# A change to a kernel

A Trainium2 kernel in raw Bass. Each change is traced through the code before it is run; then its result is given, and at the end why.

## The inputs

From the reference program:

~~~python
D_MODEL = 1024
BATCH = 1
SEQ = 256
DEPTH = 2
CTX_LEN = 256
GRID_W = 64
HEAD_DIM = 64
MIX_W = D_MODEL
A_HEADS = D_MODEL // (4 * HEAD_DIM)
A_DK = HEAD_DIM // 2
A_DV = HEAD_DIM
A_W = A_HEADS * HEAD_DIM
B_HEADS = 3 * D_MODEL // (8 * HEAD_DIM)
B_KV_HEADS = 2
B_W = B_HEADS * HEAD_DIM
B_KV_W = B_KV_HEADS * HEAD_DIM
C_HEADS = 3 * D_MODEL // (8 * HEAD_DIM)
C_W = C_HEADS * HEAD_DIM
WIN_H = 8
WIN_W = 16
Q_BLOCK = 128
ROPE_THETA = 10000.0
EPS = 1e-6
SPLIT_SIZES = (A_W, A_W, A_W, A_W, B_W, B_KV_W, B_KV_W, B_W, C_W, C_W, C_W, C_W)
IN_W = sum(SPLIT_SIZES)
N_MIXERS = 2
RMS_EPS = 1e-6
LN_EPS = 1e-5
GMLP_EXPAND = 2
GMLP_WIDTH = GMLP_EXPAND * D_MODEL
GMLP_CHUNK = 128
GMLP_GROUPS = 8
GMLP_GROUP_WIDTH = GMLP_WIDTH // GMLP_GROUPS
HEADS_PER_GROUP = D_MODEL // HEAD_DIM
DILATED_GROUPS = ((128, 1), (512, 4), (2048, 16))
N_DIL_GROUPS = len(DILATED_GROUPS)
ATTN_WIDTH = HEADS_PER_GROUP * HEAD_DIM
ATTN_BLOCK = 128
N_A_LAYERS = (DEPTH + 1) // 2
def setup_inputs(seed=0):
    out = dict(first_inputs(seed))
    for name, value in second_inputs(seed + 1).items():
        if name != "x":
            out[name + "_2"] = value
    return out
def setup_inputs(seed=0):
    import zlib
    import numpy as np
    out = dict(_drawn_inputs(seed))
    spreads = {}
    factors = {'norm_g': 4.282,
     'b_ada': 4.317,
     'diff_q_norm': 8.0,
     'diff_k_norm': 8.0,
     'lambda_q1': 5.256,
     'lambda_k1': 7.892,
     'lambda_q2': 8.0,
     'lambda_k2': 8.0,
     'diff_subln': 6.096,
     'gqa_q_norm': 8.0,
     'gqa_k_norm': 8.0,
     'nat_q_norm': 8.0,
     'nat_k_norm': 8.0,
     'nat_rpb': 8.0,
     'a_ln_b_2': 30.265,
     'norm_post_2': 4.885,
     'a_ln_g_2': 8.0,
     'a_b_s_2': 4.253}
    for name, (base, spread) in spreads.items():
        noise = np.random.default_rng([zlib.crc32(name.encode()), seed]).standard_normal(out[name].shape)
        drawn = base * np.exp(spread * noise) if base else spread * noise
        out[name] = jnp.asarray(drawn.astype(out[name].dtype))
    for name, factor in factors.items():
        out[name] = (out[name] * factor).astype(out[name].dtype)
    return out
~~~

## The kernel

This version passes the check below. Parts that the changes do not touch are left out, as marked.

~~~python
import math
from contextlib import ExitStack
import numpy as np
import concourse.bass as bass
from concourse import mybir
F32 = mybir.dt.float32
F32R = mybir.dt.float32r
ALU = mybir.AluOpType
ACT = mybir.ActivationFunctionType
AX = mybir.AxisListType.X
P = 128
D = 1024
SEQ = 256
KT = D // P
NC = 512
HD = 64
A_HEADS, B_HEADS, B_KV, C_HEADS = 4, 6, 2, 6
EPS = 1e-6
LN_EPS = 1e-5
NEG = -1e30
# ... lines 21 to 27 stand in the diff
DIL = 3
DIL_HEADS = D // HD
RAW = 3
SPLIT = 4
X_TILES, CTX_TILES = (0, 1), (2, 3)
# ... lines 33 to 38 left out
DIN_COLS = [2 * i for i in range(9)] + [18, 19] + [2 * i + 1 for i in range(9)]
GIN_COLS = [4, 5, 6, 7, 0, 1, 2, 3, 8, 9, 10, 11]
BEFORE = {"out0": "in0", "in1": "out0", "out1": "in1", "gin": "out1", "gout": "gin", "din": "gout", "dout": "din"}
def tiles_of(ph):
    return ALL_TILES if ph in ("in0", "out0", "in1") else X_TILES
# ... lines 44 to 49 left out
PIECES = (ada_pieces(0, range(4)) + pieces_of("in0") + ada_pieces(0, (4, 5)) + ada_pieces(1, range(6)) + pieces_of("out0") + pieces_of("in1")
          + pieces_of("out1") + pieces_of("gin") + pieces_of("gout") + pieces_of("din") + pieces_of("dout"))
PIECE_AT = {p: n for n, p in enumerate(PIECES)}
# ... lines 53 to 55 left out
SCORE_BANKS, TURN_BANK, OUT_BANK = (4, 5), 6, 7
# ... lines 57 to 64 left out
CHUNK_VALUES = {1: (0, 256, 0), 3: (0, 128, 256), 5: (256, 256, 384), 6: (0, 128, 640)}
CHUNK_GATES = {1: (256, 256, 0), 3: (128, 384, 256), 6: (128, 384, 640)}
# ... lines 67 to 70 left out
    lo, w = columns_of(ph, c, tt)
    if ph == "in1" and tt in CTX_TILES:
        need = {0: (256, 512), 1: (0, 256), 2: (384, 512), 3: (0, 128), 4: (384, 512), 5: (0, 512), 6: (0, 128)}[c]
        lo, hi = need
# ... lines 75 to 86 left out
    return {p: i for i, p in enumerate(slots)}
def fill_of(layer):
# ... lines 89 to 95 stand in the diff
    else:
        first = 24
    tts = ALL_TILES if layer == 0 else X_TILES
    for i, tt in enumerate(tts):
# ... lines 100 to 105 left out
    def __init__(self, sem, name, known, step=1):
        self.sem, self.name, self.known, self.step, self.value, self.found = sem, name, known, step, 0, {}
    def at(self, key):
        assert key not in self.found, (self.name, key)
        self.value += self.step
        self.found[key] = self.value
        return self.sem, self.step
    def seen(self, key):
        if self.known is None:
            return self.sem, self.step
        return self.sem, self.known[self.name][key]
def first_then_second_block(nc, a, out, known):
    counts = {}
    with ExitStack() as ctx:
        def sb(name, shape, dt=F32):
            return ctx.enter_context(nc.sbuf_tensor(name, shape, dt))
        def sem(name, step=1):
            counts[name] = Count(ctx.enter_context(nc.semaphore(name)), name, known, step)
            return counts[name]
        banks = [ctx.enter_context(nc.psum_tensor(f"bank{i}", [P, 512], F32)) for i in range(8)]
        raw = sb("raw", [P, RAW, 2, NC])
# ... lines 127 to 132 left out
        stage = sb("stage", [P, STAGE_W])
        ident = sb("ident", [P, P])
        gains = sb("gains", [P, 2, 384])
# ... lines 136 to 144 stand in the diff
        def region(at, shape):
# ... lines 146 to 153 left out
        ada_gate = region(16640, (3, D))
# ... lines 155 to 164 left out
        dil_mask = x[:, 3, 0:768].rearrange("p (g k) -> p g k", g=DIL)
# ... lines 166 to 189 stand in the diff
        def ss_of(s, n):
# ... lines 191 to 193 left out
        def tab(tt, q, which, at, d):
            at += ((tt * 2 + q) * 2 + which) * 96
# ... lines 196 to 209 stand in the diff
        h_hi_made, h_lo_made = sem("h_hi_made"), sem("h_lo_made")
        projected = sem("projected")
        head_sq, head_sum, head_rstd = sem("head_sq"), sem("head_sum"), sem("head_rstd")
        head_scaled, rope_a, rope_b = sem("head_scaled"), sem("rope_a"), sem("rope_b")
        heads_made, heads_turned = sem("heads_made"), sem("heads_turned")
# ... lines 215 to 218 left out
        probs_turned, pT_a, pT_v = sem("probs_turned"), sem("pT_a"), sem("pT_v")
        attended, recips, y_made = sem("attended"), sem("recips"), sem("y_made")
# ... lines 221 to 228 left out
        def take(eng, bank, *use):
            if bank in last_in_bank:
                eng.wait_ge(*freed(last_in_bank[bank]))
            last_in_bank[bank] = use
            bank_for[use] = bank
            return banks[bank]
        def bank_of(*use):
            return banks[bank_for[use]]
        def freed(use):
# ... lines 238 to 247 left out
            if kind == "spatial":
                return gated.seen(rest)
            if kind == "ws":
# ... lines 251 to 260 stand in the diff
                return pT_a.seen(rest[0])
            if kind == "out":
# ... lines 263 to 269 left out
        def dil_by_vector(i, part):
            return i % 2 == 1 and part == 0
# ... lines 272 to 303 left out
        prob_at = {}
        for layer in range(2):
            n = 0
            for u in units_of(layer):
                for m in range(2 if u[2] == "A" else 1):
# ... lines 309 to 315 stand in the diff
        def rope_product(eng, to, source, off, pitch, w, d, table):
            h = d // 2
            turned = bass.AP(source, off + h, [[pitch, P], [d, w // d], [-h, 2], [1, h]])
            return eng.tensor_tensor(to.rearrange("p (n a h) -> p n a h", a=2, h=h), turned,
                                     table.rearrange("p (a h) -> p a h", a=2).unsqueeze(1).broadcast_to([P, w // d, 2, h]),
                                     ALU.mult)
# ... lines 322 to 339 left out
        def prob_free(layer, n):
            u, m = prob_user(layer, n)
            return weighed.seen(u) if m else probs_turned.seen(u)
# ... lines 343 to 366 left out
        def _(sp):
            sp.dma_start(rows[0:8, :], a["c"].rearrange("b (k p) -> (b k) p", p=P)).then_inc(*start_loads["rows"].at(0))
            sp.dma_start(rows[8:16, :], a["c_ctx"].rearrange("(k p) -> k p", p=P)).then_inc(*start_loads["rows"].at(1))
# ... lines 370 to 375 stand in the diff
                    if was[0].startswith("ada"):
                        sp.wait_ge(*ada_used.seen(was))
                    else:
# ... lines 379 to 396 stand in the diff
            o = out[0].rearrange("(t p) d -> t p d", p=P)
            for tt in X_TILES:
                sp.wait_ge(*added.seen(("dout", 1, tt)))
# ... lines 400 to 402 left out
        def _(pe):
            ring = [0]
            def ada_piece(layer, j, pair):
                name = f"ada{layer}"
# ... lines 407 to 434 stand in the diff
                    bank = take(pe, 6 + half, "norm", ph, tt, half)
                    for i in range(4):
                        kt = half * 4 + i
                        mm = pe.transpose(bank[:, i * P:(i + 1) * P], xn[tt % 2][:, kt * P:(kt + 1) * P], ident[:, :])
# ... lines 439 to 512 left out
            def attention1(layer):
# ... lines 514 to 518 left out
                def score(u, i):
# ... lines 520 to 526 left out
                    for m in range(2 if kind == "A" else 1):
# ... lines 528 to 538 left out
                        mm = pe.matmul(bank[:, k0:512], qkT[base:base + d, tq, qt * P:(qt + 1) * P],
                                       qkT[base:base + d, tk, k0:512], start=True, stop=True)
                        mm.then_inc(*scores.at((u, m)))
# ... lines 542 to 548 stand in the diff
                    mm.then_inc(*probs_turned.at(u))
                def attend(i):
                    u = units[i]
                    _, qt, kind, h = u
                    if h == 0 and qt == 0:
                        c = {"A": 1, "B": 3, "C": 6}[kind]
# ... lines 555 to 561 stand in the diff
                        mm = pe.matmul(bank[:, 0:HD], pT[i % 2][:, j * P:(j + 1) * P],
                                       vals[:, j, vcol:vcol + HD], start=(j == kt0), stop=(j == 3))
                    mm.then_inc(*attended.at(u))
                def step(i):
                    if i == 0:
                        score(units[0], 0)
                    if i + 1 < len(units):
                        score(units[i + 1], i)
# ... lines 570 to 580 stand in the diff
                                for qt in (ALL_TILES if layer == 0 else X_TILES):
# ... lines 582 to 585 left out
            def attention2():
                solo = len(steps_beside("din"))
                units = [(qt, h) for h in range(DIL_HEADS) for qt in X_TILES]
                def score(i):
# ... lines 590 to 603 left out
                    mm.then_inc(*scores.at(("dil", i)))
                def turn(i):
# ... lines 606 to 614 stand in the diff
                    if h in (0, DIL_HEADS // 2) and qt == 0:
                        for c in ([8, 5, 2] if h == 0 else [19, 16, 13]):
                            for tt in X_TILES:
# ... lines 618 to 624 stand in the diff
                        mm = pe.matmul(bank[:, 0:HD], pT2[i % 2][:, t * P:(t + 1) * P],
                                       dvals[:, kt, g, h * HD:(h + 1) * HD], start=(t == 0), stop=(t == n - 1))
                    mm.then_inc(*attended.at(("dil", i)))
                def step(i):
                    if i == 0:
# ... lines 630 to 656 stand in the diff
                for u in units_of(layer)[-2:]:
# ... lines 658 to 698 left out
        def _(act):
# ... lines 700 to 809 left out
            def attention1(layer):
# ... lines 811 to 813 left out
                def expo(u):
                    _, qt, kind, h = u
                    k0 = 0 if qt in X_TILES else 256
                    for m in range(2 if kind == "A" else 1):
                        n = n_use[0]
                        n_use[0] += 1
                        bank = bank_of("score", layer, n)
# ... lines 821 to 829 stand in the diff
                                           bias=nm_col(u, m), accum_out=zc[0])
                            act.activation(probs[slot][:, 256:512], bank[:, 256:512], ACT.Exp, bias=nm_col(u, m),
# ... lines 832 to 835 left out
                def keep_turned(i):
                    u = units[i]
                    k0 = 0 if u[1] in X_TILES else 256
                    act.wait_ge(*probs_turned.seen(u))
                    if i >= 2:
                        act.wait_ge(*attended.seen(units[i - 2]))
                    act.activation(pT[i % 2][:, k0:512], bank_of("pT", u)[:, k0:512], ACT.Copy).then_inc(*pT_a.at(u))
                def diff_squares(i):
                    u = units[i]
                    if u[2] == "A":
                        key = (layer, u[1], u[3])
                        act.wait_ge(*attended.seen(u))
# ... lines 848 to 864 stand in the diff
                        if task[0] == "split":
                            split_until(SPLIT_AT[(f"out{layer}", 0, 0)] + task[1] + 1)
                return step, len(steps_beside(f"in{layer}")), len(units)
            def project_with(ph, process, attention):
# ... lines 869 to 875 stand in the diff
            act.activation(cvec[:, :, 1], cols[:, 8:16], ACT.Silu).then_inc(*setup_a.at("cvec"))
            for tt in ALL_TILES:
                act.wait_ge(*start_loads["x" if tt in X_TILES else "ctx"].seen(0))
# ... lines 879 to 942 left out
            def process_din(ph, c):
                col = DIN_COLS[c]
                for tt in X_TILES:
# ... lines 946 to 952 left out
                    else:
                        act.activation(dvals[:, tt, col // 6, (col % 2) * NC:(col % 2 + 1) * NC], src, ACT.Copy) \
                            .then_inc(*values_kept.at(u))
# ... lines 956 to 962 stand in the diff
                    if dil_by_vector(i, part):
                        continue
                    act.wait_ge(*probs_turned.seen(("dil", i, part)))
                    if i >= 2:
                        act.wait_ge(*attended.seen(("dil", i - 2)))
                    lo, n = (512, 256) if part else (0, 384)
                    act.activation(pT2[i % 2][:, lo:lo + n], bank_of("dpT", i, part)[:, 0:n], ACT.Copy).then_inc(*pT_a.at(("dil", i, part)))
# ... lines 970 to 979 stand in the diff
                    y_part("dout", tt, q)
            project("dout", process_post)
# ... lines 982 to 993 stand in the diff
            pool.dma_start(win_mask[:, :], a["window"]).then_inc(*start_loads["mask"].at(0))
# ... lines 995 to 1012 left out
                        dst = bass.AP(a["bias"].tensor, (layer * C_HEADS + h) * RPB_LINES * GRID_W * BIAS_W + 1,
                                      [[GRID_W * BIAS_W, RPB_LINES], [BIAS_W + 1, GRID_W], [1, RPB_W]])
# ... lines 1015 to 1055 left out
            def process_in(ph, c):
                for tt in tiles_of(ph):
# ... lines 1058 to 1063 left out
                    s = tt % 2
                    pool.wait_ge(*head_sum.seen(u))
# ... lines 1066 to 1073 stand in the diff
                for qt in (ALL_TILES if layer == 0 else X_TILES):
                    pool.wait_ge(*y_made.seen((layer, qt, "A", A_HEADS - 1)))
# ... lines 1076 to 1136 left out
        def _(dve):
            at = [0]
            def split_until(n):
                for i in range(at[0], min(n, len(SPLITS))):
                    p = SPLITS[i]
                    dve.wait_ge(*weights_hi.seen(p))
# ... lines 1143 to 1173 stand in the diff
                dve.wait_ge(*rstd.seen((ph, tt)))
# ... lines 1175 to 1219 left out
            def process_in(ph, c):
# ... lines 1221 to 1237 left out
                def finish(tt):
# ... lines 1239 to 1244 left out
                    for col, w_, _, name, q in CHUNK_HEADS[c]:
# ... lines 1246 to 1251 left out
                        ins = dve.tensor_tensor(t, t, g.unsqueeze(1).broadcast_to([P, k[1] // d, d]), ALU.mult)
                    if rope:
# ... lines 1254 to 1260 stand in the diff
                    if k < len(tts):
# ... lines 1262 to 1277 left out
            def attention1(layer):
                units = units_of(layer)
                fill = fill_of(layer)
                def unit_max(u):
                    _, qt, kind, h = u
                    k0 = 0 if qt in X_TILES else 256
                    for m in range(2 if kind == "A" else 1):
                        n = prob_at[(u, m)]
                        bank = bank_of("score", layer, n)
                        dve.wait_ge(*scores.seen((u, m)))
                        if kind == "C" and qt in X_TILES:
# ... lines 1289 to 1298 stand in the diff
                def weigh(u):
                    _, qt, kind, h = u
                    k0 = 0 if qt in X_TILES else 256
                    n = prob_at[(u, 0)]
                    rz = sm(RZ + n % 8)
                    if kind == "A":
                        z0 = z_col(u, 0)[0]
                        dve.wait_ge(*exps.seen((layer, n + 1)))
                        dve.reciprocal(sm(RZ + n % 8, 2), sm(Z + 2 * (n % 4), 4).rearrange("p (m z) -> p m z", z=2)[:, :, 0]) \
                            .then_inc(*recips.at((u, "both")))
# ... lines 1309 to 1315 stand in the diff
                        dve.tensor_tensor(z_col(u, 0)[0], z_col(u, 0)[0], z_col(u, 0)[1], ALU.add).then_inc(*weighed.at(u))
# ... lines 1317 to 1321 left out
                def output(u):
                    _, qt, kind, h = u
                    dve.wait_ge(*attended.seen(u))
                    if kind == "A":
                        dve.wait_ge(*diff_sum.seen((layer, qt, h)))
                    dve.wait_ge(*recips.seen(u))
                    col = {"A": 0, "B": 256, "C": 640}[kind] + h * HD
                    g = gate[:, qt, col:col + HD]
                    dve.scalar_tensor_tensor(g, bank_of("out", u)[:, 0:HD], sm(RZ + prob_at[(u, 0)] % 8), g, ALU.mult, ALU.mult) \
                        .then_inc(*y_made.at(u))
# ... lines 1332 to 1349 stand in the diff
                        if task[0] == "split":
                            split_until(SPLIT_AT[(f"out{layer}", 0, 0)] + task[1] + 1)
                return step, len(steps_beside(f"in{layer}")), len(units)
            def project_with(ph, process, attention):
# ... lines 1354 to 1363 stand in the diff
                    ins = dve.tensor_tensor_reduce(st(5120 + 32 * (2 * layer + i), 32), lam[:, 2 * i, layer, :], lam[:, 2 * i + 1, layer, :],
# ... lines 1365 to 1374 left out
            for layer in range(2):
# ... lines 1376 to 1378 left out
                dve.wait_ge(*setup_v.seen(("lam", layer)))
                dve.tensor_scalar(sm(NLAM + layer), sm(NLAM + layer), -lam_init, None, ALU.add).then_inc(*setup_v.at(("nlam", layer)))
# ... lines 1381 to 1387 stand in the diff
            project_with("in0", process_in, attention1(0))
# ... lines 1389 to 1447 left out
            def process_din(ph, c):
                for tt in X_TILES:
# ... lines 1450 to 1464 left out
                    rope_product(dve, swapped[tt], bank, 0, 512, NC, HD, tabs[:, t + HD:t + 2 * HD]).then_inc(*dil_rope.at(u))
            def dil_max(i):
# ... lines 1467 to 1476 stand in the diff
                                             mask, -1.0, -NEG, ALU.add, ALU.min, sm(DNM + i % 4)).then_inc(*row_max.at(("dil", i)))
# ... lines 1478 to 1483 left out
            def dil_step(i):
                if i == 0:
# ... lines 1486 to 1492 stand in the diff
                    dve.reciprocal(sm(DRZ + j % 4), sm(DZ + j % 4)).then_inc(*recips.at(("dil", j)))
                    dve.wait_ge(*recips.seen(("dil", j)))
                    dve.wait_ge(*attended.seen(("dil", j)))
# ... lines 1496 to 1506 stand in the diff
                    y_part("dout", tt, q)
# ... lines 1508 to 1515 left out
    row, col = (t // GRID_W).astype(np.float32), (t % GRID_W).astype(np.float32)
# ... lines 1517 to 1535 left out
    dil = [np.where((rel >= 0) & (rel % r == 0) & (rel <= w), 0.0, NEG) for w, r in ((128, 1), (512, 4), (2048, 16))]
# ... lines 1537 to 1545 left out
        a["bias"] = nc.dram_tensor("bias", (2 * C_HEADS * RPB_LINES, GRID_W, BIAS_W), F32).ap()
# ... lines 1547 to 1552 left out
~~~

## The check

Each version is built for the chip and then run in the instruction-level simulator with its race detector on. The run must end, and the outputs must be finite and agree with the reference within bounds. A version can fail by a data race, a semaphore race, a deadlock, NaN or inf, wrong values, a read of memory that it has not written, or a refusal by the build. The simulator fills memory that was never written with NaN and refuses most reads of bytes that still belong to an earlier tile.

## Change 1, to the kernel above

~~~diff
--- before.py
+++ after.py
@@ -21,7 +21,8 @@
 GRID_W, WIN_H, WIN_W = 64, 8, 16
 RPB_W = 2 * WIN_W - 1
 BIAS_W = GRID_W + 2 * WIN_W
-STAGE_W = 6208
+ROWS = 56 + 2 * 24
+STAGE_W = 6144
 RPB_LINES = 7
 GMLP = 2 * D
 GROUPS = 8
@@ -89,7 +90,7 @@
     first = len(steps_beside(f"in{layer}"))
     tasks = {}
     if layer == 0:
-        todo = [("ada", la, j, pair) for la, js in ((0, (4, 5)), (1, range(6))) for j in js for pair in range(5)]
+        todo = [("ada", la, j, pair) for la, js in ((0, (4, 5)), (1, range(6))) for j in js for pair in range(5 if j >= 4 else 4)]
         for i, t in enumerate(todo):
             tasks[first + i] = t
         first += len(todo)
@@ -136,9 +137,9 @@
         base_tab = sb("base_tab", [P, 2, 3, 48])
         tabs = sb("tabs", [P, 2 * 2 * 2 * 96])
         win_mask = sb("win_mask", [P, GRID_W])
-        cols = sb("cols", [P, 56])
+        cols = sb("cols", [P, ROWS])
         cvec = sb("cvec", [P, KT, 2])
-        sel = sb("sel", [3, 2, P])
+        ones = sb("ones", [P, P])
         ada_cols = sb("ada_cols", [P, 16, 2])
         a_scale = sb("a_scale", [P, KT, 2])
         small = sb("small", [P, 240])
@@ -166,24 +167,24 @@
         def st(at, n):
             return stage[:, at:at + n]
         heads = [st(512 * i, 512) for i in range(4)]
-        swapped = [st(2048 + 512 * i, 512) for i in range(2)]
-        sq = st(3072, 512)
-        probs = [st(3584 + 512 * i, 512) for i in range(3)]
+        swapped = [st(2048, 512), st(2560, 512)]
+        sq = st(2560, 512)
+        probs = [st(3072 + 512 * i, 512) for i in range(4)]
         pT = [st(5120 + 512 * i, 512) for i in range(2)]
-        diff_junk = st(6144, 64)
-        probs2 = [st(3072 + 768 * i, 768) for i in range(2)]
+        probs2 = [st(3072, 768), st(3840, 768), gains[:, :, :].rearrange("p l c -> p (l c)")]
         pT2 = [st(4608 + 768 * i, 768) for i in range(2)]
         xn = [st(1024 * i, 1024) for i in range(2)]
         vt = [st(2048 + 1024 * i, 1024) for i in range(2)]
         junk = st(4096, 512)
         silu_z = [st(2048 + 512 * i, 512) for i in range(4)]
         out_part = [st(0, 512), st(512, 512)]
-        ada_row = [st(2048, 512), st(2560, 512)]
-        rows = stage[0:56, 4608:4608 + P]
+        diagonal = [st(2048, 512), st(2560, 512)]
+        rows = stage[0:ROWS, 4608:4608 + P]
         far = stage[0:2 * C_HEADS * RPB_LINES, 4736:4736 + BIAS_W]
         lam = st(4832, 256).rearrange("p (f l d) -> p f l d", f=4, l=2)
         SS, RS, NM, Z, RZ, NM1 = 0, 8, 12, 16, 224, 24
         DIFF_SS, DIFF_RS, LN_MV, LN_RS, POST_SS, POST_SUM, POST_RS = 32, 48, 64, 68, 70, 74, 76
+        GATE_COLS = 232
         DNM, DZ, DRZ, HEAD_SS, HEAD_RS, LAM_SUM, LAM_EXP, NLAM, POWER, STATS = 80, 84, 88, 96, 128, 160, 164, 168, 170, 172
         def sm(col, n=1):
             return small[:, col:col + n]
@@ -196,14 +197,15 @@
             return tabs[:, at:at + d]
         landed = [sem(f"landed{i}", 16) for i in range(RAW)]
         start_loads = {n: sem(f"loaded_{n}", 16) for n in (
-            "rows", "x", "ctx", "tab", "mask", "gains", "lambdas", "b_ada0", "b_ada1", "bias", "ln", "ws",
+            "rows", "x", "ctx", "tab", "mask", "gains", "lambdas", "bias", "ln", "ws",
             "post", "dil_tab", "dil_mask")}
         stored = sem("stored", 16)
         bias_out = sem("bias_out", 16)
         setup_v, setup_p, setup_a, setup_t = sem("setup_v"), sem("setup_p"), sem("setup_a"), sem("setup_t")
         weights_hi, weights_lo, piece_used = sem("weights_hi"), sem("weights_lo"), sem("piece_used")
         ada_used = sem("ada_used")
-        ada_row_kept, ada_post, ada_kept = sem("ada_row_kept"), sem("ada_post"), sem("ada_kept")
+        ada_kept, gate_cols_kept, diagonals = sem("ada_kept"), sem("gate_cols_kept"), sem("diagonals")
+        gate_spread, gate_kept = sem("gate_spread"), sem("gate_kept")
         ada_scale_made = sem("ada_scale_made")
         squares, rstd, normed = sem("squares"), sem("rstd"), sem("normed")
         tpose, scaled_v, scaled_a = sem("tpose"), sem("scaled_v"), sem("scaled_a")
@@ -251,10 +253,10 @@
                 return setup_a.seen("ws_turned" + str(rest[0]))
             if kind == "rows":
                 return setup_v.seen("cols")
-            if kind == "row":
-                return ada_row_kept.seen(rest)
-            if kind == "col":
+            if kind == "ada":
                 return ada_kept.seen(rest)
+            if kind == "spread":
+                return gate_kept.seen(rest)
             if kind == "score":
                 return exps.seen(rest)
             if kind == "pT":
@@ -309,7 +311,7 @@
                     prob_at[(u, m)] = n
                     n += 1
         def prob_slot(layer, u, m):
-            return prob_at[(u, m)] % 3
+            return prob_at[(u, m)] % 4
         def dil_score_place(i, g):
             nk = (i % 2 + 1) * P
             return (g * nk, 0) if nk == P or g < 2 else (0, 1)
@@ -370,6 +372,7 @@
             sp.dma_start(rows[16:32, :], a["norm_g"].rearrange("l (k p) -> (l k) p", p=P)).then_inc(*start_loads["rows"].at(2))
             sp.dma_start(rows[32:48, :], a["norm_pre_2"].rearrange("l (k p) -> (l k) p", p=P)).then_inc(*start_loads["rows"].at(3))
             sp.dma_start(rows[48:56, :], a["a_b_s_2"][0]).then_inc(*start_loads["rows"].at(4))
+            sp.dma_start(rows[56:ROWS, :], a["b_ada"].rearrange("l (k p) -> (l k) p", p=P)).then_inc(*start_loads["rows"].at(5))
             for n, p in enumerate(PIECES):
                 if n >= RAW:
                     was = PIECES[n - RAW]
@@ -379,18 +382,6 @@
                         sp.wait_ge(*weights_hi.seen(was))
                         sp.wait_ge(*weights_lo.seen(was))
                 sp.dma_start(raw[:, n % RAW, :, :], weight_source(p)).then_inc(*landed[n % RAW].at(p))
-                if p[0].startswith("ada") and p[2] == 3:
-                    layer, j = int(p[0][3]), p[1]
-                    g = layer * 6 + j
-                    if g >= 2:
-                        was = (f"ada{(g - 2) // 6}", (g - 2) % 6)
-                        if was != ("ada0", 3) and was != ("ada0", 2):
-                            sp.wait_ge(*ada_post.seen(was))
-                        else:
-                            sp.wait_ge(*projected.seen(("in0", 6, 3)))
-                            sp.wait_ge(*heads_turned.seen(("in0", 5, 3)))
-                    sp.dma_start(ada_row[g % 2][2:3, :], a["b_ada"][layer:layer + 1, j * NC:(j + 1) * NC]) \
-                        .then_inc(*start_loads[f"b_ada{g % 2}"].at(g))
                 if n == 2:
                     sp.dma_start(x[:, 0:2, :], a["x"][0].rearrange("(t p) d -> p t d", p=P)).then_inc(*start_loads["x"].at(0))
                     sp.dma_start(x[:, 2:4, :], a["ctx"][0].rearrange("(t p) d -> p t d", p=P)).then_inc(*start_loads["ctx"].at(0))
@@ -407,28 +398,20 @@
                 p = (name, j, pair)
                 pe.wait_ge(*landed[PIECE_AT[p] % RAW].seen(p))
                 if pair == 0:
-                    take(pe, 3, "row", name, j)
+                    take(pe, 3, "ada", name, j)
+                bank = bank_of("ada", name, j)
                 for k in range(2):
                     kt = pair * 2 + k
-                    mm = pe.matmul(banks[3][0:2, :], cvec[:, kt, :], raw[:, PIECE_AT[p] % RAW, k, :],
-                                   start=(kt == 0), stop=(kt == KT - 1))
+                    for i in range(4):
+                        mm = pe.matmul(bank[:, 2 * i:2 * i + 2], raw[:, PIECE_AT[p] % RAW, k, i * P:(i + 1) * P], cvec[:, kt, :],
+                                       start=(kt == 0 and i == 0), stop=(kt == KT - 1 and i == 3))
                 mm.then_inc(*ada_used.at(p))
-            def ada_post_step(layer, j):
+            def spread_gates(layer, j):
                 name = f"ada{layer}"
-                g = layer * 6 + j
-                pe.wait_ge(*start_loads[f"b_ada{g % 2}"].seen(g))
-                row = ada_row[g % 2]
-                if j < 4:
-                    bank = take(pe, 3, "col", name, j)
-                    for i in range(4):
-                        mm = pe.matmul(bank[:, 2 * i:2 * i + 2], row[0:3, i * P:(i + 1) * P], sel[0:3, :, 0],
-                                       start=(i == 0), stop=(i == 3))
-                    mm.then_inc(*ada_post.at((name, j)))
-                else:
-                    for who in range(2 if layer == 0 else 1):
-                        key = (name, j, "x") if who == 0 and layer == 0 else (name, j)
-                        bank = take(pe, 3, "col", *key)
-                        pe.matmul(bank[:, :], sel[0:3, who, :], row[0:3, :], start=True, stop=True).then_inc(*ada_post.at(key))
+                for who in range(2 if layer == 0 else 1):
+                    pe.wait_ge(*diagonals.seen((name, j, who)))
+                    bank = take(pe, 3, "spread", name, j, who)
+                    pe.matmul(bank[:, :], ones[:, :], diagonal[who], start=True, stop=True).then_inc(*gate_spread.at((name, j, who)))
             def norm_turns(ph, tt):
                 pe.wait_ge(*normed.seen((ph, tt)))
                 for half in range(2):
@@ -542,7 +525,7 @@
                 def turn(i):
                     u = units[i]
                     pe.wait_ge(*(weighed.seen(u) if u[2] == "A" else exps.seen((layer, prob_at[(u, 0)]))))
-                    bank = take(pe, TURN_BANK if i < solo or i % 2 else 0, "pT", u)
+                    bank = take(pe, TURN_BANK if i + 1 < solo or i % 2 else 0, "pT", u)
                     kt0 = 0 if u[1] in X_TILES else 2
                     for j in range(kt0, 4):
                         mm = pe.transpose(bank[:, j * P:(j + 1) * P], probs[prob_slot(layer, u, 0)][:, j * P:(j + 1) * P], ident[:, :])
@@ -555,7 +538,7 @@
                         for tt in ALL_TILES:
                             pe.wait_ge(*values_kept.seen((ph, c, tt)))
                     pe.wait_ge(*pT_a.seen(u))
-                    bank = take(pe, OUT_BANK if i + 1 < solo or i % 2 else 1, "out", u)
+                    bank = take(pe, OUT_BANK if i + 2 < solo or i % 2 else 1, "out", u)
                     vcol = h * HD if kind == "A" else 256 + (h // 3) * HD if kind == "B" else 384 + h * HD
                     kt0 = 0 if qt in X_TILES else 2
                     for j in range(kt0, 4):
@@ -570,11 +553,11 @@
                     for task in fill.get(i, ()):
                         if task[0] == "ada":
                             _, la, j, pair = task
-                            ada_piece(la, j, pair) if pair < 4 else ada_post_step(la, j)
-                    if i >= 1:
-                        attend(i - 1)
-                    if i < len(units):
-                        turn(i)
+                            ada_piece(la, j, pair) if pair < 4 else spread_gates(la, j)
+                    if 0 <= i - 1 < len(units):
+                        turn(i - 1)
+                    if i >= 2:
+                        attend(i - 2)
                     for task in fill.get(i, ()):
                         if task[0] == "y":
                             if task[1] == 0:
@@ -606,9 +589,9 @@
                     n = DIL * (i % 2 + 1)
                     pe.wait_ge(*exps.seen(("dil", i)))
                     for part, lo in enumerate(range(0, n, 4)):
-                        bank = take(pe, TURN_BANK if i < solo or (i + part) % 2 else 0, "dpT", i, part)
+                        bank = take(pe, TURN_BANK if i + 1 < solo or (i + part) % 2 else 0, "dpT", i, part)
                         for t in range(lo, min(lo + 4, n)):
-                            mm = pe.transpose(bank[:, (t - lo) * P:(t - lo + 1) * P], probs2[i % 2][:, t * P:(t + 1) * P], ident[:, :])
+                            mm = pe.transpose(bank[:, (t - lo) * P:(t - lo + 1) * P], probs2[i % 3][:, t * P:(t + 1) * P], ident[:, :])
                         mm.then_inc(*probs_turned.at(("dil", i, part)))
                 def attend(i):
                     qt, h = units[i]
@@ -618,7 +601,7 @@
                                 pe.wait_ge(*values_kept.seen(("din", c, tt)))
                     for part in range(qt + 1):
                         pe.wait_ge(*freed(("dpT", i, part)))
-                    bank = take(pe, OUT_BANK if i + 1 < solo or i % 2 else 1, "dout", i)
+                    bank = take(pe, OUT_BANK if i + 2 < solo or i % 2 else 1, "dout", i)
                     n = DIL * (qt + 1)
                     for t in range(n):
                         g, kt = t // (qt + 1), t % (qt + 1)
@@ -630,27 +613,26 @@
                         score(0)
                     if i + 1 < len(units):
                         score(i + 1)
-                    if i >= 1:
-                        attend(i - 1)
-                    if i < len(units):
-                        turn(i)
+                    if 0 <= i - 1 < len(units):
+                        turn(i - 1)
+                    if i >= 2:
+                        attend(i - 2)
                 return step, solo, len(units)
             def project_with(ph, attention):
                 step, solo, units = attention
                 slots = steps_beside(ph)
                 project(ph, None, lambda p: step(slots[p]) if p in slots else None)
-                for i in range(solo, units + 1):
+                for i in range(solo, units + 2):
                     step(i)
             pe.wait_ge(*setup_p.seen("ident"))
-            pe.wait_ge(*start_loads["rows"].seen(4))
+            pe.wait_ge(*start_loads["rows"].seen(5))
             bank = take(pe, 6, "rows")
-            pe.transpose(bank[:, 0:56], rows[:, :], ident[0:56, 0:56]).then_inc(*setup_t.at("rows"))
+            pe.transpose(bank[:, 0:ROWS], rows[:, :], ident[0:ROWS, 0:ROWS]).then_inc(*setup_t.at("rows"))
             pe.wait_ge(*setup_a.seen("cvec"))
-            pe.wait_ge(*setup_p.seen("sel"))
+            pe.wait_ge(*setup_p.seen("ones"))
             for j in range(4):
                 for pair in range(4):
                     ada_piece(0, j, pair)
-                ada_post_step(0, j)
             project_with("in0", attention1(0))
             for layer in range(2):
                 ph = f"out{layer}"
@@ -821,9 +803,8 @@
                         slot = prob_slot(layer, u, m)
                         zc = z_col(u, m)
                         act.wait_ge(*row_max.seen((u, m)))
-                        if n >= 3:
-                            act.wait_ge(*prob_free(layer, n - 3))
                         if n >= 4:
+                            act.wait_ge(*prob_free(layer, n - 4))
                             act.wait_ge(*recips.seen(prob_user(layer, n - 4)[0]))
                         if kind == "C" and qt in X_TILES:
                             act.activation(probs[slot][:, 0:256], probs[slot][:, 0:256], ACT.Exp, scale=-1.0,
@@ -848,17 +829,17 @@
                         act.wait_ge(*recips.seen(u))
                         if i:
                             act.wait_ge(*diff_sum.seen((layer, units[i - 1][1], units[i - 1][3])))
-                        act.activation(diff_junk, bank_of("out", u)[:, 0:HD], ACT.Square, scale=sm(RZ + prob_at[(u, 0)] % 8),
+                        act.activation(bank_of("out", u)[:, HD:2 * HD], bank_of("out", u)[:, 0:HD], ACT.Square, scale=sm(RZ + prob_at[(u, 0)] % 8),
                                        accum_out=sm(DIFF_SS + 4 * u[1] + u[3])).then_inc(*diff_sum.at(key))
                 def step(i):
                     if i == 0:
                         expo(units[0])
+                    if 0 <= i - 1 < len(units):
+                        keep_turned(i - 1)
                     if i + 1 < len(units):
                         expo(units[i + 1])
-                    if i < len(units):
-                        keep_turned(i)
-                    if i >= 1:
-                        diff_squares(i - 1)
+                    if i >= 2:
+                        diff_squares(i - 2)
                     for task in fill.get(i, ()):
                         if task[0] == "y":
                             y_part(f"out{layer}", task[1], 0)
@@ -869,7 +850,7 @@
                 step, solo, units = attention
                 slots = steps_beside(ph)
                 project(ph, process, lambda p: step(slots[p]) if p in slots else None)
-                for i in range(solo, units + 1):
+                for i in range(solo, units + 2):
                     step(i)
             act.wait_ge(*setup_v.seen("cols"))
             act.activation(cvec[:, :, 0], cols[:, 0:8], ACT.Silu)
@@ -956,7 +937,7 @@
             def dil_exp(i):
                 n = DIL * P * (i % 2 + 1)
                 act.wait_ge(*row_max.seen(("dil", i)))
-                act.activation(probs2[i % 2][:, 0:n], probs2[i % 2][:, 0:n], ACT.Exp, scale=-1.0,
+                act.activation(probs2[i % 3][:, 0:n], probs2[i % 3][:, 0:n], ACT.Exp, scale=-1.0,
                                bias=sm(DNM + i % 4), accum_out=sm(DZ + i % 4)).then_inc(*exps.at(("dil", i)))
             def dil_keep(i):
                 for part in range(i % 2 + 1):
@@ -970,10 +951,10 @@
             def dil_step(i):
                 if i == 0:
                     dil_exp(0)
+                if 0 <= i - 1 < 32:
+                    dil_keep(i - 1)
                 if i < 31:
                     dil_exp(i + 1)
-                if i < 32:
-                    dil_keep(i)
             project_with("din", process_din, (dil_step, len(steps_beside("din")), 32))
             for tt in X_TILES:
                 for q in range(2):
@@ -982,12 +963,10 @@
         @block.gpsimd
         def _(pool):
             pool.memset(ident[:, :], 0.0).then_inc(*setup_p.at("zero"))
-            pool.memset(sel[:, :, :], 1.0).then_inc(*setup_p.at("ones"))
-            pool.wait_ge(*setup_p.seen("ones"))
+            pool.memset(ones[:, :], 1.0).then_inc(*setup_p.at("ones"))
+            pool.wait_ge(*setup_p.seen("zero"))
             pool.affine_select(out=ident[:, :], in_=ident[:, :], compare_op=ALU.not_equal, fill=1.0, base=0,
                                pattern=[[-1, P]], channel_multiplier=1).then_inc(*setup_p.at("ident"))
-            pool.affine_select(out=sel[:, :, :], in_=sel[:, :, :], compare_op=ALU.not_equal, fill=0.0, base=-1,
-                               pattern=[[1, 2], [0, P]], channel_multiplier=1).then_inc(*setup_p.at("sel"))
             pool.memset(sm(POWER), -0.5).then_inc(*setup_p.at("power"))
             half = sm(POWER)
             pool.dma_start(base_tab[:, :, :, :], a["rope_1"].rearrange("(t p) a d -> p t a d", p=P)).then_inc(*start_loads["tab"].at(0))
@@ -1066,8 +1045,10 @@
                     power(rs_of(s, n), ss_of(s, n), n, 1.0 / d, EPS, head_rstd, u)
                     if c in (0, 2) and tt in X_TILES:
                         pool.wait_ge(*head_scaled.seen(u))
+                        if tt == 1:
+                            pool.wait_ge(*heads_made.seen((ph, c, 0)))
                         for col, w, d, name, q in CHUNK_HEADS[c]:
-                            ins = rope_product(pool, swapped[s][:, col:col + w], stage, 512 * tt + col, STAGE_W, w, d,
+                            ins = rope_product(pool, swapped[0][:, col:col + w], stage, 512 * tt + col, STAGE_W, w, d,
                                                tab(tt, q, 1, 0 if name == "A" else 32, d))
                         ins.then_inc(*rope_b.at(u))
             def diff_norm(layer):
@@ -1143,31 +1124,31 @@
                     dve.tensor_tensor(w_lo[:, i % SPLIT, :, :], raw[:, PIECE_AT[p] % RAW, :, :],
                                       w_hi[:, i % SPLIT, :, :].bitcast(F32), ALU.subtract).then_inc(*weights_lo.at(p))
                 at[0] = max(at[0], n)
-            def ada_row_step(layer, j):
-                name, g = f"ada{layer}", layer * 6 + j
-                dve.wait_ge(*ada_used.seen((name, j, 3)))
-                if g >= 2:
-                    dve.wait_ge(*ada_post.seen((f"ada{(g - 2) // 6}", (g - 2) % 6)))
-                if g == 4:
-                    dve.wait_ge(*heads_made.seen(("in0", 5, 3)))
-                dve.tensor_copy(ada_row[g % 2][0:2, :], banks[3][0:2, :]).then_inc(*ada_row_kept.at((name, j)))
             def ada_keep_step(layer, j):
                 name = f"ada{layer}"
-                if j < 4:
-                    dve.wait_ge(*ada_post.seen((name, j)))
-                    dve.tensor_copy(ada_cols[:, 4 * j:4 * j + 4, :], banks[3][:, 0:8].rearrange("p (k w) -> p k w", w=2)) \
-                        .then_inc(*ada_kept.at((name, j)))
-                    if j == 3:
-                        dve.wait_ge(*ada_kept.seen((name, j)))
-                        g = cols[:, 16 + 8 * layer:24 + 8 * layer].unsqueeze(2).broadcast_to([P, KT, 2])
-                        dve.scalar_tensor_tensor(a_scale[:, :, :], ada_cols[:, 8:16, :], 1.0, g, ALU.add, ALU.mult) \
-                            .then_inc(*ada_scale_made.at(f"in{layer}"))
-                else:
+                dve.wait_ge(*ada_used.seen((name, j, 3)))
+                to = ada_cols[:, 4 * j:4 * j + 4, :] if j < 4 else sm(GATE_COLS, 8).rearrange("p (k w) -> p k w", w=2)
+                b = 56 + 24 * layer + 4 * j
+                dve.tensor_tensor(to, bank_of("ada", name, j)[:, 0:8].rearrange("p (k w) -> p k w", w=2),
+                                  cols[:, b:b + 4].unsqueeze(2).broadcast_to([P, 4, 2]), ALU.add).then_inc(*ada_kept.at((name, j)))
+                dve.wait_ge(*ada_kept.seen((name, j)))
+                if j == 3:
+                    g = cols[:, 16 + 8 * layer:24 + 8 * layer].unsqueeze(2).broadcast_to([P, KT, 2])
+                    dve.scalar_tensor_tensor(a_scale[:, :, :], ada_cols[:, 8:16, :], 1.0, g, ALU.add, ALU.mult) \
+                        .then_inc(*ada_scale_made.at(f"in{layer}"))
+                if j >= 4:
+                    if (layer, j) == (0, 4):
+                        dve.wait_ge(*heads_made.seen(("in0", 5, 3)))
                     for who in range(2 if layer == 0 else 1):
-                        key = (name, j, "x") if who == 0 and layer == 0 else (name, j)
-                        dve.wait_ge(*ada_post.seen(key))
-                        dve.tensor_copy(ada_gate[:, 2 * layer + who, (j - 4) * NC:(j - 3) * NC], banks[3][:, :]) \
-                            .then_inc(*ada_kept.at(key))
+                        for i in range(4):
+                            ins = dve.tensor_scalar(diagonal[who][:, i * P:(i + 1) * P], ident[:, :], sm(GATE_COLS + 2 * i + who), None, ALU.mult)
+                        ins.then_inc(*diagonals.at((name, j, who)))
+            def gate_keep_step(layer, j):
+                for who in range(2 if layer == 0 else 1):
+                    key = (f"ada{layer}", j, who)
+                    dve.wait_ge(*gate_spread.seen(key))
+                    dve.tensor_copy(ada_gate[:, 2 * layer + who, (j - 4) * NC:(j - 3) * NC], bank_of("spread", *key)[:, :]) \
+                        .then_inc(*gate_kept.at(key))
             def normalise(ph, tt):
                 if tt == 0 and ph in BEFORE:
                     dve.wait_ge(*added.seen((BEFORE[ph], 1, tiles_of(BEFORE[ph])[-1])))
@@ -1254,7 +1235,7 @@
                         ins.then_inc(*rope_a.at(u))
                         dve.wait_ge(*rope_a.seen(u))
                         t = heads[tt][:, lo:lo + w]
-                        ins = dve.tensor_tensor(t, t, swapped[tt % 2][:, lo:lo + w], ALU.add)
+                        ins = dve.tensor_tensor(t, t, swapped[0][:, lo:lo + w], ALU.add)
                     ins.then_inc(*heads_made.at(u))
                 tts = tiles_of(ph)
                 for k in range(len(tts) + 2):
@@ -1289,10 +1270,10 @@
                             dve.tensor_reduce(sm(NM1 + n % 4), bank[:, 256:512], AX, ALU.max, negate=True).then_inc(*row_max.at((u, "ctx")))
                             dve.wait_ge(*row_max.seen((u, "ctx")))
                             dve.wait_ge(*bias_masked.seen(layer))
-                            if n >= 3:
-                                dve.wait_ge(*prob_free(layer, n - 3))
+                            if n >= 4:
+                                dve.wait_ge(*prob_free(layer, n - 4))
                             near = nat_bias[:, h, 2 - 2 * qt:6 - 2 * qt, :].rearrange("p m k -> p (m k)")
-                            dve.tensor_tensor_reduce(probs[n % 3][:, 0:256], bank[:, 0:256], near, -1.0, sm(NM1 + n % 4),
+                            dve.tensor_tensor_reduce(probs[n % 4][:, 0:256], bank[:, 0:256], near, -1.0, sm(NM1 + n % 4),
                                                      ALU.add, ALU.min, nm_col(u, m)).then_inc(*row_max.at((u, m)))
                         else:
                             dve.tensor_reduce(nm_col(u, m), bank[:, k0:512], AX, ALU.max, negate=True).then_inc(*row_max.at((u, m)))
@@ -1309,7 +1290,7 @@
                         dve.wait_ge(*recips.seen((u, "both")))
                         dve.tensor_scalar(sm(NM1 + 4), sm(RZ + n % 8 + 1), sm(NLAM + layer), z0, ALU.mult, ALU.mult).then_inc(*recips.at(u))
                         dve.wait_ge(*recips.seen(u))
-                        p0, p1 = probs[n % 3][:, k0:512], probs[(n + 1) % 3][:, k0:512]
+                        p0, p1 = probs[n % 4][:, k0:512], probs[(n + 1) % 4][:, k0:512]
                         dve.scalar_tensor_tensor(p0, p1, sm(NM1 + 4), p0, ALU.mult, ALU.add).then_inc(*weighed.at(u))
                     elif kind == "C" and qt in X_TILES:
                         dve.wait_ge(*exps.seen((layer, n)))
@@ -1332,18 +1313,18 @@
                 def step(i):
                     if i == 0:
                         unit_max(units[0])
+                    if i + 1 < len(units):
+                        unit_max(units[i + 1])
                     if i < len(units):
                         weigh(units[i])
-                    if i + 1 < len(units):
-                        unit_max(units[i + 1])
                     tasks = fill.get(i, ())
                     for task in tasks:
                         if task[0] == "ada" and task[3] == 3:
-                            ada_row_step(*task[1:3])
+                            ada_keep_step(*task[1:3])
                         if task[0] == "ada" and task[3] == 4:
-                            ada_keep_step(*task[1:3])
-                    if i >= 1:
-                        output(units[i - 1])
+                            gate_keep_step(*task[1:3])
+                    if i >= 2:
+                        output(units[i - 2])
                     for task in tasks:
                         if task[0] == "y":
                             y_part(f"out{layer}", task[1], 0)
@@ -1354,10 +1335,10 @@
                 step, solo, units = attention
                 slots = steps_beside(ph)
                 project(ph, process, lambda p: step(slots[p]) if p in slots else None)
-                for i in range(solo, units + 1):
+                for i in range(solo, units + 2):
                     step(i)
             dve.wait_ge(*setup_t.seen("rows"))
-            dve.tensor_copy(cols[:, :], bank_of("rows")[:, 0:56]).then_inc(*setup_v.at("cols"))
+            dve.tensor_copy(cols[:, :], bank_of("rows")[:, 0:ROWS]).then_inc(*setup_v.at("cols"))
             dve.wait_ge(*start_loads["lambdas"].seen((3, 1)))
             for layer in range(2):
                 for i in range(2):
@@ -1381,7 +1362,6 @@
             for tt in X_TILES:
                 normalise("in0", tt)
             for j in range(4):
-                ada_row_step(0, j)
                 ada_keep_step(0, j)
             norm("in0", True, 2)
             dve.wait_ge(*tabs_made.seen(0))
@@ -1467,10 +1447,10 @@
                 qt = i % 2
                 nk = (qt + 1) * P
                 dve.wait_ge(*scores.seen(("dil", i)))
-                if i >= 2:
-                    dve.wait_ge(*probs_turned.seen(("dil", i - 2, (i - 2) % 2)))
+                if i >= 3:
+                    dve.wait_ge(*probs_turned.seen(("dil", i - 3, (i - 3) % 2)))
                 mask = dil_mask[:, :, 2 * P - nk:2 * P]
-                to = probs2[i % 2]
+                to = probs2[i % 3]
                 bank = bank_of("dscore", i, 0)
                 if qt == 0:
                     dve.tensor_tensor_reduce(to[:, 0:384].rearrange("p (g k) -> p g k", g=3), bank[:, 0:384].rearrange("p (g k) -> p g k", g=3),
@@ -1486,7 +1466,7 @@
                     dil_max(0)
                 if i < 31:
                     dil_max(i + 1)
-                j = i - 1
+                j = i - 2
                 if j >= 0:
                     qt, h = j % 2, j // 2
                     dve.wait_ge(*exps.seen(("dil", j)))
@@ -1496,11 +1476,12 @@
                     g = dgate[:, qt, h * HD:(h + 1) * HD]
                     dve.scalar_tensor_tensor(g, bank_of("dout", j)[:, 0:HD], sm(DRZ + j % 4), g, ALU.mult, ALU.mult) \
                         .then_inc(*y_made.at(("dil", j)))
-                if i < 32 and dil_by_vector(i, 0):
-                    dve.wait_ge(*probs_turned.seen(("dil", i, 0)))
-                    if i >= 2:
-                        dve.wait_ge(*attended.seen(("dil", i - 2)))
-                    dve.tensor_copy(pT2[i % 2][:, 0:512], bank_of("dpT", i, 0)[:, 0:512]).then_inc(*pT_v.at(("dil", i, 0)))
+                j = i - 1
+                if 0 <= j < 32 and dil_by_vector(j, 0):
+                    dve.wait_ge(*probs_turned.seen(("dil", j, 0)))
+                    if j >= 2:
+                        dve.wait_ge(*attended.seen(("dil", j - 2)))
+                    dve.tensor_copy(pT2[j % 2][:, 0:512], bank_of("dpT", j, 0)[:, 0:512]).then_inc(*pT_v.at(("dil", j, 0)))
             project_with("din", process_din, (dil_step, len(steps_beside("din")), 32))
             for tt in X_TILES:
                 for q in range(2):
~~~

### Trace

1. The hunks in the diff's order.
- Constants: `ROWS` is 104, `STAGE_W` 6208 -> 6144.
- `fill_of`: four instead of five tasks for ada j < 4.
- SBUF: `cols` is [P,104], `sel` gives way to `ones` [P,P]. `swapped` 2048/2560, `sq` 2560, four `probs` from 3072, no `diff_junk`, `probs2` gets a third buffer in `gains`, `diagonal` 2048/2560, `GATE_COLS` 232.
- Semaphores: `b_ada*`, `ada_row_kept`, `ada_post` go; `gate_cols_kept`, `diagonals`, `gate_spread`, `gate_kept` come.
- `freed`: kinds "ada" and "spread". `prob_slot` is mod 4.
- SP: one `b_ada` load into rows 56:104; the per-j loads go.
- PE: ada products go straight to columns in bank 3; `spread_gates`; turn lags one step and attend two, in both attentions; bank conditions shift.
- ACT: `expo` waits n-4, the square's output goes to PSUM, `keep_turned`/`dil_keep` move ahead of the exps.
- Pool: `ones`, and a `heads_made` wait before the second rope.
- DVE: `ada_keep_step`, `gate_keep_step`, max before weigh, outputs lag two, the copy in `dil_step` lags one.

2. Stage spans. `probs` ends at 3072+4*512 = 5120 and `pT` at 6144, exactly `STAGE_W`. `probs2` covers 3072:3840 and 3840:4608, and `pT2` 4608:6144. `gains` is 2*384 = 768 columns, the size needed. The rows tile is `stage[0:104, 4608:4736]`, below `far` at 4736. `RZ` occupies 224:232 and `GATE_COLS` 232:240, inside `small` of 240. All spans fit.

3. Bias columns. Layer l, chunk j starts at `56 + 24 * layer + 4 * j`; the last is 56+24+20 = 100, read to 104. SP's sixth load makes the count 96, and PE waits `seen(5)` = 96, the full total. The transpose gives [128,104] with `ident[0:ROWS, 0:ROWS]`. DVE's later read of `cols` follows `ada_used`, which follows `cvec`, which follows `setup_v` "cols". Closed.

4. Ada accumulation in bank 3. Is one start enough for four column pairs? `start=(kt == 0 and i == 0)` clears the bank's bits; columns 2..7 at kt=0 then overwrite, and kt 1..7 add. The Trainium skill's page on PSUM states exactly this idiom for disjoint columns. `freed` for "ada" is `ada_kept.seen((name, j))`, incremented after the read. Closed.

5. Gates. `diagonal[who][k, i*128+k]` holds the gate column, and `ones` as stationary sums over partitions, so every row receives the gate vector. PE waits `diagonals`, DVE waits `gate_spread`. For who=1, PE's take waits `gate_kept` of who=0, which `gate_keep_step` supplies without needing who=1. Rewriting a diagonal for (0,5) follows `gate_keep_step(0,4)` on DVE. Before (0,4), `heads_made(("in0",5,3))` covers the rope's use of `swapped[0]`. Closed on the printed lines.

6. Pool rope with a single `swapped[0]`. For tt=1 it waits `heads_made((ph,c,0))`, which needs `rope_b` of tt=0, already issued. For chunk 2, tt=0, `head_scaled` comes from DVE after its chunk 0 adds. No cycle is visible; parts of the DVE loop are left out.

7. `attention1`, A units i-1, i, i+1. Slots are (0,1), (2,3), (0,1). ACT step i does `keep_turned(i-1)` and then `expo(i+1)`, which waits `probs_turned(i-1)`. PE step i issues `score(i+1)`, which needs `exps` of unit i from ACT step i-1, and then `turn(i-1)`. The turn needs `weighed(i-1)` from DVE step i-1 and a bank freed by `pT_a`. `attend(i-2)` needs `pT_a(i-2)` and bank 7 freed by `output(i-3)` in DVE step i-1. RZ holds three A units, 6 of 8 columns. No cycle here: every turn bank is emptied by ACT, which does not wait on the attend of the same PE step before `keep_turned`.

8. The square's output in bank 7, columns 64:128, is fp32, so ScalarE may write it. DVE's output of the same bank waits `diff_sum`. Closed.

9. Dilated attention, buffers. DVE step i runs `dil_max(i + 1)` into `probs2[(i+1)%3]` and waits `probs_turned` of i-2, issued in PE step i-1. For i+1 = 3 that is unit 0 in slot 0. ACT's exp follows `row_max`. Closed.

10. Dilated attention, order of the engines, at step 2. PE:
`score(3)`; `turn(1)`; `attend(0)`.
For unit 1, n = 6, so parts 0 (tiles 0..3) and 1 (tiles 4..5). The bank is `TURN_BANK if i + 1 < solo or (i + part) % 2 else 0`. With solo > 2, both parts take bank 6. Part 1's `take` waits `freed` of ("dpT",1,0). `dil_by_vector(1, 0)` is true and ACT `continue`s past it, so the only copy that empties that bank is DVE's `tensor_copy` with `pT_v.at(("dil", j, 0))`.

11. Where does that copy stand on DVE? Step 2: `dil_max(3)`, then `j = i - 2` = 0 with `dve.wait_ge(*attended.seen(("dil", j)))`, then `j = i - 1` = 1 and the copy. So the copy of unit 1 stands behind a wait for `attended(0)`. PE issues `attend(0)` only after `turn(1)` is complete, including part 1. Could an earlier PE step have attended unit 0? Step 1 has `if i >= 2` false, so no. PE waits for `pT_v(1,0)`, DVE waits for `attended(0)`: a closed cycle.

12. Was the cycle there before? The old PE step 1 did `attend(0)` and then `turn(1)`; the old DVE step 1 did output 0 and then the copy of 1. Those orders agree. The new code swapped PE's pair but not DVE's.

13. Does solo exceed 2? `steps_beside` is left out. Units of heads 0..7 need only chunks up to 8 for values, while `DIN_COLS` has 20 chunks, so eleven chunks run afterwards. The schedule exists to fill those, and 16 units are available. A solo of 2 or less is implausible. In the non-solo case part 1 of an odd unit takes bank 0, last held by the even unit's turn and emptied by ACT, so no cycle arises there.

14. Ranking. The layouts, ada path and first attentions close on the printed lines. The din phase's cycle among PE part 1, DVE's output and PE's attend does not depend on timing; it holds on every schedule once solo exceeds 2. The forecast is a deadlock at dilated step 2, with PE and DVE waiting on each other.

Verdict before the run: it deadlocks (chance of passing: 6 in 100).

### Result

The version deadlocked.

~~~text
DeadlockException: Deadlock detected!
simulate(): machine quiescent with 28 timeline(s) still parked — deadlock:
  core 0 I-10106: parked on SemWait { wait: SyncWait { sync_type: semaphore, id: 157, ant_name: Some("probs_turned"), wait_mode: sem_ge_imm, wait_value: Some(99), wait_reg: None }, receive_overhead_ns: 8 }
  core 0 I-10908: parked on SemWait { wait: SyncWait { sync_type: semaphore, id: 175, ant_name: Some("dil_rope"), wait_mode: sem_ge_imm, wait_value: Some(15), wait_reg: None }, receive_overhead_ns: 35 }
[cut]
~~~

## Trying a fix

Step 11 found it. After 96 earlier turns, `probs_turned` 99 is unit 1's part 1, which PE holds until DVE copies part 0. `dil_rope` 15 is a DVE increment, likely behind the same blocked step. The message is cut. Moving the DVE copy ahead of the output restores agreement.

~~~diff
--- before.py
+++ after.py
@@ -1467,4 +1467,10 @@
                 if i < 31:
                     dil_max(i + 1)
+                j = i - 1
+                if 0 <= j < 32 and dil_by_vector(j, 0):
+                    dve.wait_ge(*probs_turned.seen(("dil", j, 0)))
+                    if j >= 2:
+                        dve.wait_ge(*attended.seen(("dil", j - 2)))
+                    dve.tensor_copy(pT2[j % 2][:, 0:512], bank_of("dpT", j, 0)[:, 0:512]).then_inc(*pT_v.at(("dil", j, 0)))
                 j = i - 2
                 if j >= 0:
@@ -1477,10 +1483,4 @@
                     dve.scalar_tensor_tensor(g, bank_of("dout", j)[:, 0:HD], sm(DRZ + j % 4), g, ALU.mult, ALU.mult) \
                         .then_inc(*y_made.at(("dil", j)))
-                j = i - 1
-                if 0 <= j < 32 and dil_by_vector(j, 0):
-                    dve.wait_ge(*probs_turned.seen(("dil", j, 0)))
-                    if j >= 2:
-                        dve.wait_ge(*attended.seen(("dil", j - 2)))
-                    dve.tensor_copy(pT2[j % 2][:, 0:512], bank_of("dpT", j, 0)[:, 0:512]).then_inc(*pT_v.at(("dil", j, 0)))
             project_with("din", process_din, (dil_step, len(steps_beside("din")), 32))
             for tt in X_TILES:
~~~

At step i DVE now copies unit i-1 before it waits for `attended` of i-2, matching PE's turn then attend. The copy's own wait, for `attended` of i-3, belongs to PE's preceding step, so no cycle remains. Every copy and output is still issued once, and no count or space changes. The remaining risk is a race or wrong value later in the phase, such as the third buffer in `gains`, which the deadlock hid. Chance of passing: 85 in 100.

The patched version passed the check.

The run confirms that with the DVE copy moved the program ends and its outputs agree; the patched version was not run on a chip. The patch cures the fault and keeps the change whole. In DVE's program order output i-2 now follows the copy's wait for unit i-1. `attention1` needs no such mend, since ACT's `keep_turned` comes first there. The try's 96 earlier turns rest on the left-out `units_of`.

## Why change 1 failed

Each engine meets its waits in program order, so a copy that frees a bank must not stand behind a wait for work that PE issues only after taking that bank again. The rule comes from the code. Before the change PE attended first, which protected DVE's output-then-copy order. A chip would hang as well; the Trainium skill's page "Debugging Trainium Hangs" names unsatisfiable semaphore waits as a cause.

The trace in hindsight. The forecast of a deadlock at dilated step 2 was right. Steps 10 and 11 decided it, and step 12 holds. Step 13 rested on the left-out `steps_beside`; its count of eleven chunks after chunk 8 holds, and the stall supports a solo above 2. Step 6 rested partly on left-out DVE lines. The patched version keeps the layouts, the ada path and the first attentions of the change, and its passing run settles those doubts for the simulator only.

To carry over. When a software pipeline's turn and attend swap places on the engine that issues them, find each bank that it now takes again before the attend, as where one unit's turn takes the same bank twice, and check that the copy that frees that bank does not stand behind a wait on that attend.
